# A change to a kernel

A Trainium2 kernel in raw Bass. Each change is traced through the code before it is run; then its result is given, and at the end why.

## The inputs

From the reference program:

~~~python
D_MODEL = 1024
BATCH = 1
SEQ = 512
DEPTH = 1
EPS = 1e-6
D_FF = 2816
MLA_HEADS = 8
QK_NOPE = 64
QK_ROPE = 32
V_DIM = 64
Q_LORA = 384
KV_LORA = 256
ROPE_THETA = 10000.0
DIL_PATTERNS = ((128, 1), (512, 4), (2048, 16))
DIL_GROUPS = len(DIL_PATTERNS)
DIL_HEADS_PER_GROUP = 8
DIL_HEADS = DIL_GROUPS * DIL_HEADS_PER_GROUP
DIL_HEAD_DIM = 64
MAX_DIL = max(r for _, r in DIL_PATTERNS)
NUM_BUCKETS = 32
MAX_DISTANCE = 2048
BLK = 128
MLA_WIDTH = MLA_HEADS * V_DIM
DIL_WIDTH = DIL_HEADS_PER_GROUP * DIL_HEAD_DIM
IN_SIZES = (Q_LORA, KV_LORA, QK_ROPE,
            DIL_HEADS * DIL_HEAD_DIM, DIL_HEADS * DIL_HEAD_DIM, DIL_HEADS * DIL_HEAD_DIM,
            D_MODEL, D_MODEL)
D_IN = int(sum(IN_SIZES))
IN_OFFSETS = tuple(int(v) for v in np.cumsum(IN_SIZES)[:-1])
NEG_INF = -1e30
kernel_name = "hybrid_mla_dilated_gated_macaron"
_drawn_inputs = setup_inputs
def setup_inputs(seed: int = 0) -> dict:
    key = jax.random.key(seed)
    ks = jax.random.split(key, 24)
    def w(k, shape, fan_in):
        return jax.random.normal(k, shape, jnp.float32) * (fan_in ** -0.5)
    def gain(k, shape):
        return 1.0 + 0.02 * jax.random.normal(k, shape, jnp.float32)
    x = jax.random.normal(ks[0], (BATCH, SEQ, D_MODEL), jnp.float32)
    offset = jax.random.randint(ks[1], (BATCH, 1), 0, 4096, dtype=jnp.int32)
    positions = offset + jnp.arange(SEQ, dtype=jnp.int32)[None, :]
    L = DEPTH
    return {
        "x": x,
        "positions": positions,
        "rel_bias": 0.5 * jax.random.normal(ks[2], (NUM_BUCKETS, DIL_HEADS), jnp.float32),
        "norm_final": gain(ks[3], (D_MODEL,)),
        "ffn1_norm": gain(ks[4], (L, D_MODEL)),
        "ffn1_w_gate": w(ks[5], (L, D_MODEL, D_FF), D_MODEL),
        "ffn1_w_up": w(ks[6], (L, D_MODEL, D_FF), D_MODEL),
        "ffn1_w_down": w(ks[7], (L, D_FF, D_MODEL), D_FF),
        "mix_norm": gain(ks[8], (L, D_MODEL)),
        "w_in": w(ks[9], (L, D_MODEL, D_IN), D_MODEL),
        "b_gate": 0.01 * jax.random.normal(ks[10], (L, 2 * D_MODEL), jnp.float32),
        "q_norm": gain(ks[11], (L, Q_LORA)),
        "w_uq": w(ks[12], (L, Q_LORA, MLA_HEADS * (QK_NOPE + QK_ROPE)), Q_LORA),
        "kv_norm": gain(ks[13], (L, KV_LORA)),
        "w_ukv": w(ks[14], (L, KV_LORA, MLA_HEADS * (QK_NOPE + V_DIM)), KV_LORA),
        "w_br_mla": w(ks[15], (L, MLA_WIDTH, D_MODEL), MLA_WIDTH),
        "w_br_dil": w(ks[16], (L, DIL_WIDTH, D_MODEL), DIL_WIDTH),
        "w_out": w(ks[17], (L, D_MODEL, D_MODEL), D_MODEL),
        "ffn2_norm": gain(ks[18], (L, D_MODEL)),
        "ffn2_w_gate": w(ks[19], (L, D_MODEL, D_FF), D_MODEL),
        "ffn2_w_up": w(ks[20], (L, D_MODEL, D_FF), D_MODEL),
        "ffn2_w_down": w(ks[21], (L, D_FF, D_MODEL), D_FF),
    }
def setup_inputs(seed=0):
    import zlib
    import numpy as np
    out = dict(_drawn_inputs(seed))
    spreads = {}
    factors = {'norm_final': 8.997,
     'ffn1_norm': 6.653,
     'mix_norm': 8.0,
     'b_gate': 64.0,
     'q_norm': 8.0,
     'kv_norm': 8.0,
     'ffn2_norm': 20.25}
    for name, (base, spread) in spreads.items():
        noise = np.random.default_rng([zlib.crc32(name.encode()), seed]).standard_normal(out[name].shape)
        drawn = base * np.exp(spread * noise) if base else spread * noise
        out[name] = __import__('jax').numpy.asarray(drawn.astype(out[name].dtype))
    for name, factor in factors.items():
        out[name] = (out[name] * factor).astype(out[name].dtype)
    return out
~~~

## The kernel

This version passes the check below. Parts that the changes do not touch are left out, as marked.

~~~python
import math
from contextlib import ExitStack
import concourse.bass as bass
import numpy as np
from concourse import mybir
F32 = mybir.dt.float32
F32R = mybir.dt.float32r
I32 = mybir.dt.int32
ALU = mybir.AluOpType
ACT = mybir.ActivationFunctionType
AX = mybir.AxisListType
P = 128
SEQ = 512
BLOCKS = SEQ // P
D_MODEL = 1024
KM = D_MODEL // P
# ... lines 17 to 19 left out
MLA_HEADS, QK_NOPE, QK_ROPE, V_DIM = 8, 64, 32, 64
QK_DIM = QK_NOPE + QK_ROPE
Q_LORA, KV_LORA = 384, 256
KQ, KKV = Q_LORA // P, KV_LORA // P
# ... lines 24 to 46 left out
TILES = 8
# ... lines 48 to 50 left out
LORA_TILES = KQ + KKV
WARM_UP = 6
UP_BANKS = 4
# ... lines 54 to 56 left out
PIECES = {}
# ... lines 58 to 65 left out
        PIECES[name], CHUNKS[name] = n, c
# ... lines 67 to 123 left out
def decoder_layer(nc, x_t, positions, rel_bias, gains_in, tables, onehot_in, mask_in, ffn, w_latent, w_lora_up,
# ... lines 125 to 138 left out
    with ctx:
        x = sb("x", [P, KM, SEQ])
        act_hi = sb("act_hi", [P, KM, SEQ], F32R)
        act_lo = sb("act_lo", [P, KM, SEQ], F32R)
# ... lines 143 to 148 left out
        rstd = sb("rstd", [P, SEQ])
        sumsq = sb("sumsq", [P, SEQ])
        square = sb("square", [P, SEQ])
        work = sb("work", [P, 4, SEQ])
        rope = sb("rope", [P, SEQ])
# ... lines 154 to 179 left out
        sumsq_kv = shared("sumsq_kv", [P, SEQ])
        rstd_q = shared("rstd_q", [P, SEQ])
        rstd_kv = shared("rstd_kv", [P, SEQ])
        rope_q = shared("rope_q", [P, SEQ])
        rotated = shared("rotated", [P, SEQ])
        mla_q = shared("mla_q", [P, 2, SEQ])
        mla_k = shared("mla_k", [P, 2, SEQ])
# ... lines 187 to 204 left out
        bank = [ctx.enter_context(nc.psum_tensor(f"bank{i}", [P, SEQ], F32)) for i in range(8)]
        raw_loaded = [sem(f"raw_loaded{i}") for i in range(RAW)]
        hi_ready, lo_ready = sem("hi_ready"), sem("lo_ready")
        piece_done = sem("piece_done")
        inner_done, chunk_taken = sem("inner_done"), sem("chunk_taken")
# ... lines 210 to 220 left out
        own = sem("own")
# ... lines 222 to 233 left out
        def load(sp, s, d, source, tiles):
            if s >= RAW:
                sp.wait_ge(lo_ready, s + d - (RAW - 1))
            sp.dma_start(raw[:, s % RAW, 0:tiles * P], source).then_inc(raw_loaded[s % RAW], 16)
        def split_hi(act, s, d, tiles):
            act.wait_ge(raw_loaded[s % RAW], 16 * (s // RAW + 1) + 16 // RAW * d)
            if s >= SPLIT:
                act.wait_ge(piece_done, s + d - (SPLIT - 1))
            nc.scalar.activation(w_hi[:, s % SPLIT, 0:tiles * P], raw[:, s % RAW, 0:tiles * P],
                                 ACT.Copy).then_inc(hi_ready, 1)
        def split_lo(dve, s, d, tiles):
            dve.wait_ge(hi_ready, s + d + 1)
            nc.vector.tensor_tensor(w_lo[:, s % SPLIT, 0:tiles * P], raw[:, s % RAW, 0:tiles * P],
                                    w_hi[:, s % SPLIT, 0:tiles * P].bitcast(F32),
                                    ALU.subtract).then_inc(lo_ready, 1)
        def multiply(s, tiles, out, hi, lo, start=True, stop=True, before=None):
            last = None
            for k, t in enumerate(tiles):
                if before is not None:
                    before(k)
                a = w_hi[:, s % SPLIT, t * P:(t + 1) * P]
                b = w_lo[:, s % SPLIT, t * P:(t + 1) * P]
                first, end = start and k == 0, stop and k == len(tiles) - 1
                nc.tensor.matmul(out, a, hi(k), start=first, stop=False)
                nc.tensor.matmul(out, a, lo(k), start=False, stop=False)
                last = nc.tensor.matmul(out, b, hi(k), start=False, stop=end)
            return last
        def free_chunk(pe, c, banks=2):
            pe.wait_ge(chunk_taken, c + 1 - banks)
        block = ctx.enter_context(nc.Block())
        @block.sync
        def _(sp):
            def load_up_turn(f, turn, i):
                for q in range(4):
                    if f == 0 and turn == 0 and q == 0:
                        continue
                    source = ffn[f][q % 2][bass.ds(2 * (turn + i) + q // 2, 1)]
# ... lines 271 to 299 left out
            with sp.Fori(0, PAIRS) as i:
                for q in range(10):
                    load(sp, PIECES["dil"] + q, 12 * i, w_dil[bass.ds(i, 1), q].rearrange("a p n -> p (a n)"), TILES)
                last_gate = w_dil[bass.ds(i, 1), 10].rearrange("a p n -> p (a n)")
                for part in range(2):
                    load(sp, PIECES["dil"] + 10 + part, 12 * i, last_gate[:, part * HALF * P:(part + 1) * HALF * P], HALF)
            for phase, source in (("merge", w_branches), ("out", w_out)):
                with sp.Fori(0, KM // 4) as i:
                    for q in range(4):
                        load(sp, PIECES[phase] + q, 4 * i, source[bass.ds(4 * i + q, 1)].rearrange("a p n -> p (a n)"), TILES)
# ... lines 310 to 315 left out
        def _(pool):
            pool.dma_start(position_i[QK_NOPE:P, :], positions.to_broadcast([P - QK_NOPE, SEQ])).then_inc(position_loaded, 16)
# ... lines 318 to 327 left out
            for g, width in enumerate((2 * P, P, P)):
                source = bass.AP(skew.tensor, T5_AT[g] + P - 1,
                                 [[T5_END, P], [P * (T5_END + 1), GROUP_HEADS], [1, width]])
                table = bias0[:, :, :] if g == 0 else bias12[:, g - 1, :, :]
                pool.dma_start(table, source).then_inc(bias_loaded, 16)
        @block.tensor
        def _(pe):
            def norm(k, source, out):
                pe.wait_ge(const_loaded, 16)
                pe.wait_ge(sumsq_added, k)
                nc.tensor.matmul(out, ones, source, start=True, stop=True).then_inc(norm_full, 1)
            def up_turn(f, turn, i, first=False):
                for q in range(4):
                    s = PIECES[f"up{f + 1}"] + 4 * turn + q
                    c = CHUNKS[f"up{f + 1}"] + 4 * turn + q
                    if c >= UP_BANKS:
                        free_chunk(pe, c + 4 * i, UP_BANKS)
                    pe.wait_ge(lo_ready, s + 4 * i + 1)
                    def act_chunk(k):
                        pe.wait_ge(act_split, (0, 2 * KM + KQ + KKV)[f] + k + 1)
                    multiply(s, range(TILES), bank[c % UP_BANKS][:, :], lambda k: act_hi[:, k, :],
                             lambda k: act_lo[:, k, :], before=act_chunk if first and q == 0 else None).then_inc(piece_done, 1)
                    if first and q == (1, 0)[f]:
                        norm((KM, 3 * KM + KQ + KKV)[f], sumsq[:, :], bank[7][:, :])
# ... lines 352 to 358 left out
            def down_turn(f, turn, i):
                for m in range(4):
                    c = CHUNKS[f"down{f + 1}"] + 4 * turn + m
                    free_chunk(pe, c + 4 * i)
                    for part, (a, b) in enumerate(DOWN_PARTS):
                        s = PIECES[f"down{f + 1}"] + 12 * turn + 3 * m + part
                        pe.wait_ge(lo_ready, s + 12 * i + 1)
                        pe.wait_ge(hid_split, KF * f + b)
                        multiply(s, range(b - a), bank[c % 2][:, :], lambda k: hid_hi[:, a + k, :],
                                 lambda k: hid_lo[:, a + k, :], start=part == 0, stop=part == 2).then_inc(piece_done, 1)
            def ffn_products(f):
                up_turn(f, 0, 0, first=True)
                with pe.Fori(0, KF // 2 - 1) as i:
                    up_turn(f, 1, i)
                with pe.Fori(0, 2) as i:
                    down_turn(f, 0, i)
            def project(s, d, c, bank_of, before=None):
                free_chunk(pe, c)
                pe.wait_ge(lo_ready, s + d + 1)
                multiply(s, range(TILES), bank_of, lambda k: act_hi[:, k, :], lambda k: act_lo[:, k, :],
                         before=before).then_inc(piece_done, 1)
            pe.wait_ge(zeros_ready, 1)
            for _ in range(WARM_UP):
                nc.tensor.matmul(bank[7][:, :], work[:, 0, 0:P], work[:, 0, :], start=True, stop=True)
            ffn_products(0)
            for q in range(6):
                c = CHUNKS["latent"] + q
# ... lines 386 to 398 stand in the diff
                for part, tiles in enumerate((range(KQ, LORA_TILES), range(KQ))):
                    free_chunk(pe, c + part + 6 * i)
                    base = tiles[0]
                    multiply(s, tiles, bank[(c + part) % 2][:, :], lambda k: lat_hi[:, base + k, :],
                             lambda k: lat_lo[:, base + k, :]).then_inc(piece_done if part else inner_done, 1)
            def turn_values(h, i):
                unit = 4 * h
                for b in range(BLOCKS):
                    last = nc.tensor.transpose(bank[5 + unit % 2][:, b * V_DIM:(b + 1) * V_DIM],
                                               mla_vt[QK_NOPE:P, b * P:(b + 1) * P], ident[QK_NOPE:P, QK_NOPE:P])
                last.then_inc(turned, 1)
            def score(h, i):
                pe.wait_ge(head_ready, h + 2 * i + 1)
                for b, (out, diagonal) in enumerate(((bank[2][:, 0:P], bank[2][:, 0:P]),
                                                     (bank[3][:, 0:2 * P], bank[3][:, P:2 * P]),
                                                     (bank[2][:, P:SEQ], bank[2][:, 3 * P:SEQ]),
                                                     (bank[4][:, :], bank[4][:, 3 * P:SEQ]))):
                    nc.tensor.matmul(out, mla_q[0:QK_DIM, h % 2, b * P:(b + 1) * P],
                                     mla_k[0:QK_DIM, h % 2, 0:(b + 1) * P], start=True, stop=False, skip_group_check=True)
# ... lines 418 to 443 left out
            def attention(h, i, s, d):
# ... lines 445 to 450 left out
                if h < MLA_HEADS - 1:
                    lora(s, d, h + 1, i)
                    c = gate_chunk(h)
                    project(s + 1, d, c + 6 * i, bank[c % 2][:, :], turn_early)
# ... lines 455 to 459 left out
            s = PIECES["mla"]
            pe.wait_ge(mask_ready, 2)
            pe.wait_ge(act_split, 2 * KM + KQ + KKV)
            lora(s, 0, 0, 0)
            project(s + 1, 0, gate_chunk(-1), bank[gate_chunk(-1) % 2][:, :])
# ... lines 465 to 469 left out
            def tokens(g, b):
                return slice(b * P, (b + 1) * P) if g == 0 else slice(b, SEQ, BLOCKS)
            def dil_score(g, i):
                for e in range(2):
# ... lines 474 to 476 left out
                    rows = slice(HEAD_DIM * e, HEAD_DIM * (e + 1))
                    one, two = (bank[2], bank[3]) if e == 0 else (bank[4], bank[7])
                    for b in range(BLOCKS):
                        if g == 0:
                            out = (one[:, 0:P], one[:, P:3 * P], two[:, 0:2 * P], two[:, 2 * P:SEQ])[b]
                            keys = slice(max(b - 1, 0) * P, (b + 1) * P)
# ... lines 483 to 523 left out
            with pe.Fori(0, PAIRS) as i:
                s, d, c, e = PIECES["dil"], 12 * i, CHUNKS["dil"], 11 * i
                def dil_project(q):
                    free_chunk(pe, c + e + max(q, 1))
                    pe.wait_ge(lo_ready, s + d + q + 1)
                    multiply(s + q, range(TILES), bank[(c + q) % 2][:, :], lambda k: act_hi[:, k, :],
                             lambda k: act_lo[:, k, :]).then_inc(piece_done, 1)
                def last_gate(part):
                    if part == 0:
                        free_chunk(pe, c + e + 10)
                    pe.wait_ge(lo_ready, s + d + 10 + part + 1)
                    base = part * HALF
                    multiply(s + 10 + part, range(HALF), bank[(c + 10) % 2][:, :], lambda k: act_hi[:, base + k, :],
                             lambda k: act_lo[:, base + k, :], start=part == 0, stop=part == 1).then_inc(piece_done, 1)
# ... lines 538 to 541 left out
                pe.wait_ge(chunk_taken, c + e + 2)
# ... lines 543 to 545 left out
                pe.wait_ge(chunk_taken, c + e + 4)
# ... lines 547 to 549 left out
                pe.wait_ge(chunk_taken, c + e + 6)
                dil_score(2, i)
                dil_project(7)
                pe.wait_ge(chunk_taken, c + e + 7)
                turn_dil_values(0, i)
                dil_project(8)
                pe.wait_ge(chunk_taken, c + e + 8)
# ... lines 557 to 567 left out
                pe.wait_ge(chunk_taken, c + e + 9)
# ... lines 569 to 579 left out
            with pe.Fori(0, KM // 4) as i:
                for q in range(4):
                    s, c = PIECES["merge"] + q, CHUNKS["merge"] + 2 * q
                    pe.wait_ge(lo_ready, s + 4 * i + 1)
                    for branch in range(2):
                        base = branch * PAIRS
                        free_chunk(pe, c + branch + 8 * i)
                        last = multiply(s, range(base, base + PAIRS), bank[branch][:, :], lambda k: act_hi[:, base + k, :],
                                        lambda k: act_lo[:, base + k, :],
                                        before=(lambda k: pe.wait_ge(mixed_split, base + k + 1)) if q == 0 else None)
                        last.then_inc(piece_done if branch else inner_done, 1)
            with pe.Fori(0, KM // 4) as i:
                for q in range(4):
                    s, c = PIECES["out"] + q, CHUNKS["out"] + q
                    free_chunk(pe, c + 4 * i)
                    pe.wait_ge(lo_ready, s + 4 * i + 1)
                    multiply(s, range(TILES), bank[c % 2][:, :], lambda k: merged_hi[:, k, :], lambda k: merged_lo[:, k, :],
                             before=(lambda k: pe.wait_ge(merged_split, k + 1)) if q == 0 else None).then_inc(piece_done, 1)
            ffn_products(1)
            norm(4 * KM + KQ + KKV, sumsq[:, :], bank[7][:, :])
        @block.scalar
        def _(act):
            act.dma_start(gains[:, :], gains_in).then_inc(gains_loaded, 16)
            act.dma_start(const[:, C_FREQ:C_END], tables[:, C_FREQ:C_END]).then_inc(scalars_loaded, 16)
            def round_scaled(source, gain, hi):
                act.wait_ge(gains_loaded, 16)
                nc.scalar.activation(hi, source, ACT.Copy, scale=gain).then_inc(act_rounded, 1)
            def round_chunk(k, source, gain, hi):
                if hi is not None:
                    round_scaled(source, gain, hi)
# ... lines 610 to 612 left out
                nc.scalar.activation(square[:, :], source, ACT.Square).then_inc(squared, 1)
# ... lines 614 to 618 left out
            def split_first(q, s, d, step):
                for n in SPLIT_FIRST[q] if s > q else SPLIT_AT_START[q]:
                    split_hi(act, s - q + n, d, TILES)
                if q == 0:
                    step()
            def up_turn(f, turn, i, first=False):
                for q in range(4):
                    s = PIECES[f"up{f + 1}"] + 4 * turn + q
                    c = CHUNKS[f"up{f + 1}"] + 4 * turn + q
                    if first:
                        split_first(q, s, 4 * i, lambda: root((0, 4)[f], bank[7][:, :], D_MODEL, square[:, :]))
                    else:
                        split_hi(act, s + 1, 4 * i, TILES)
                    j = 2 * turn + q // 2
                    act.wait_ge(chunk_taken, c + 4 * i + 1)
                    act.wait_ge(gains_loaded, 16)
                    if q % 2 == 0:
                        nc.scalar.activation(work[:, 1, :], work[:, 0, :], ACT.Silu).then_inc(silu_ready, 1)
                    else:
                        nc.scalar.activation(hid_hi[:, bass.ds(2 * i + j, 1), :],
                                             work[:, 3:4, :], ACT.Copy).then_inc(hid_rounded, 1)
            def down_turn(f, turn, i, gain, final):
                for m in range(4):
                    for part in range(3):
                        s = PIECES[f"down{f + 1}"] + 12 * turn + 3 * m + part
                        if not (final and m == 3 and part == 2):
                            following = DOWN_PARTS[(part + 1) % 3]
                            split_hi(act, s + 1, 12 * i, following[1] - following[0])
                    act.wait_ge(chunk_taken, CHUNKS[f"down{f + 1}"] + 4 * turn + m + 4 * i + 1)
                    k = 4 * turn + m
                    chunk = bass.ds(4 * i + k, 1)
                    before = (KM, 3 * KM + KQ + KKV)[f]
                    if gain is None:
                        round_chunk(4 * i + k + before, x[:, chunk, :], None, None)
                    else:
                        round_chunk(4 * i + k + before, x[:, chunk, :], gains[:, bass.ds(4 * i + k + gain, 1)],
                                    act_hi[:, chunk, :])
            for k in range(KM):
                act.wait_ge(x_loaded[k], 16)
                round_scaled(x[:, k, :], gains[:, G_FFN1 + k:G_FFN1 + k + 1], act_hi[:, k, :])
                if k == 0:
                    split_hi(act, 0, 0, TILES)
            split_hi(act, 1, 0, TILES)
            for k in range(KM):
                if k >= 2:
                    act.wait_ge(sumsq_added, k - 1)
                nc.scalar.activation(first_squares[k % 2], x[:, k, :], ACT.Square).then_inc(squared, 1)
                if k == 3:
                    split_hi(act, 2, 0, TILES)
            nc.scalar.mul(half_bias[:, :], gains[:, G_BIAS:G_BIAS + 2 * KM], 0.5).then_inc(setup_act, 1)
            up_turn(0, 0, 0, first=True)
            with act.Fori(0, KF // 2 - 1) as i:
                up_turn(0, 1, i)
            act.wait_ge(angle_ready, 1)
            nc.scalar.activation(rope[QK_NOPE:P, :], rope[QK_NOPE:P, :], ACT.Sin,
                                 scale=const[QK_NOPE:P, C_SIGN:C_SIGN + 1]).then_inc(setup_act, 1)
            with act.Fori(0, 2) as i:
                down_turn(0, 0, i, G_MIX, False)
            for q in range(6):
# ... lines 678 to 687 stand in the diff
                if n is not None:
                    act.wait_ge(chunk_taken, CHUNKS["latent"] + q + 1)
                    round_chunk(2 * KM + q, work[:, q % 2, :], gains[:, G_Q + n:G_Q + n + 1], lat_hi[:, n, :])
                if q == 0:
# ... lines 692 to 698 stand in the diff
                act.wait_ge(setup_act, 1)
                nc.scalar.activation(gates[:, bass.ds(k, 1), :], work[:, 0:1, :], ACT.Tanh,
                                     bias=half_bias[:, bass.ds(k, 1)], scale=0.5).then_inc(gate_ready, 1)
            def take_values(h, i):
                act.wait_ge(turned, 4 * h + 8 * i + 1)
                nc.scalar.copy(mla_v[:, :, :].rearrange("p b n -> p (b n)"),
                               bank[5 + (4 * h) % 2][:, 0:BLOCKS * V_DIM]).then_inc(turned_taken, 1)
            def exponentials(h, i):
                for b, source in enumerate((bank[2][:, 0:P], bank[3][:, 0:2 * P], bank[2][:, P:SEQ], bank[4][:, :])):
                    if b == 0:
                        act.wait_ge(mla_max, h + 2 * i + 1)
                    row = b * (b + 1) // 2
                    nc.scalar.activation(mla_p[:, row * P:(row + b + 1) * P], source, ACT.Exp,
                                         bias=mla_stats[:, 1, b:b + 1], scale=MLA_SCALE,
                                         accum_out=mla_stats[:, 2, b:b + 1]).then_inc(mla_exp, 1)
            def take_probs(h, i):
# ... lines 715 to 721 left out
            def attention(h, i, s, d, following):
                take_values(h, i)
                exponentials(h, i)
                if following[0]:
                    split_hi(act, s + 2, d, following[0])
# ... lines 727 to 729 left out
                if following[1]:
                    split_hi(act, s + 3, d, following[1])
            s = PIECES["mla"]
            split_hi(act, s + 2, 0, LORA_TILES)
            gate_tanh(gate_chunk(-1), 0)
            split_hi(act, s + 3, 0, TILES)
            with act.Fori(0, PAIRS - 1) as i:
                attention(0, i, s + 2, 4 * i, (LORA_TILES, TILES))
                attention(1, i, s + 4, 4 * i, (LORA_TILES, TILES))
# ... lines 739 to 758 left out
            with act.Fori(0, PAIRS) as i:
                s, d, c, e = PIECES["dil"], 12 * i, CHUNKS["dil"], 11 * i
                for q in range(10):
                    split_hi(act, s + q + 1, d, HALF if q == 9 else TILES)
# ... lines 763 to 769 left out
                split_hi(act, s + 11, d, HALF)
                gate_tanh(c + e + 9, MLA_HEADS + 2 * i)
                for unit in range(8):
                    take_dil_probs(unit, i)
                    if unit == 4:
                        split_hi(act, s + 12, d, TILES)
                gate_tanh(c + e + 10, MLA_HEADS + 2 * i + 1)
            act.wait_ge(piece_done, PIECES["merge"])
            for k in range(2 * PAIRS):
                act.wait_ge(mixed_taken, k + 1)
                nc.scalar.copy(act_hi[:, k, :], mixed[:, k, :]).then_inc(mixed_rounded, 1)
            with act.Fori(0, KM // 4) as i:
                for q in range(4):
                    split_hi(act, PIECES["merge"] + q + 1, 4 * i, TILES)
                    act.wait_ge(merge_ready, q + 4 * i + 1)
                    act.wait_ge(gains_loaded, 16)
                    nc.scalar.copy(merged_hi[:, bass.ds(4 * i + q, 1), :], work[:, 2:3, :]).then_inc(merged_rounded, 1)
            for k in range(KM):
                split_hi(act, PIECES["out"] + k + 1, 0, TILES)
                act.wait_ge(chunk_taken, CHUNKS["out"] + k + 1)
# ... lines 790 to 797 left out
        def _(dve):
            count = {"before": 0, "turn": 0, "earlier": 0, "per": 0}
            def one():
                count["turn"] += 1
                return 1
# ... lines 803 to 809 left out
            def split_scaled(k, source, gain, hi, lo):
                dve.wait_ge(act_rounded, k + 1)
                nc.vector.scalar_tensor_tensor(out=lo, in0=source, scalar=gain, in1=hi.bitcast(F32),
                                               op0=ALU.mult, op1=ALU.subtract).then_inc(act_split, 1)
            def split_chunk(k, source, gain, hi, lo, sums, first):
# ... lines 815 to 817 left out
                if first:
                    nc.vector.tensor_copy(sums, square[:, :]).then_inc(sumsq_added, 1)
                else:
                    dve.wait_ge(sumsq_added, k)
                    nc.vector.tensor_tensor(sums, sums, square[:, :], ALU.add).then_inc(sumsq_added, 1)
            def reciprocal_root(n, root, out):
                dve.wait_ge(root_ready, n + 1)
                nc.vector.reciprocal(out, root).then_inc(rstd_ready, 1)
                dve.wait_ge(rstd_ready, n + 1)
# ... lines 827 to 831 left out
            def rotation_angles(q):
                rows = slice(QK_NOPE, P)
                a, n = rope[rows, :], turns[rows, :]
                def less_turns(part):
                    dve.wait_ge(own, so_far())
                    nc.vector.scalar_tensor_tensor(out=a, in0=n, scalar=-part, in1=a, op0=ALU.mult,
                                                   op1=ALU.add).then_inc(own, one())
                if q == 0:
                    dve.wait_ge(position_loaded, 16)
                    dve.wait_ge(scalars_loaded, 16)
                    nc.vector.tensor_copy(n, position_i[rows, :]).then_inc(own, one())
                    dve.wait_ge(own, so_far())
                    nc.vector.tensor_scalar(a, n, const[rows, C_FREQ:C_FREQ + 1], None, ALU.mult).then_inc(own, one())
                elif q == 1:
                    dve.wait_ge(own, so_far())
                    nc.vector.tensor_scalar(n, a, 1.0 / (2 * math.pi), const[rows, C_TURN:C_TURN + 1],
                                            ALU.mult, ALU.add).then_inc(own, one())
                    for magic in (1.5 * 2 ** 23, -1.5 * 2 ** 23):
                        dve.wait_ge(own, so_far())
                        nc.vector.tensor_scalar(n, n, magic, None, ALU.add).then_inc(own, one())
# ... lines 852 to 854 left out
                else:
                    dve.wait_ge(own, so_far())
                    nc.vector.tensor_scalar(a, a, const[rows, C_PHASE:C_PHASE + 1], None, ALU.add).then_inc(own, one())
# ... lines 858 to 866 left out
            def up_turn(f, turn, i, first=False, rotate=False):
                for q in range(4):
                    s = PIECES[f"up{f + 1}"] + 4 * turn + q
# ... lines 870 to 872 left out
                    if first:
                        split_first(q, s, 4 * i, lambda: reciprocal_root((0, 4)[f], square[:, :], rstd[:, :]))
                    else:
                        split_lo(dve, s + 1, 4 * i, TILES)
                    if q % 2 == 0:
                        dve.wait_ge(piece_done, s + 4 * i + 1)
                        nc.vector.tensor_tensor(work[:, 0, :], bank[c % UP_BANKS][:, :], rstd[:, :], ALU.mult).then_inc(chunk_taken, 1)
                    else:
                        dve.wait_ge(silu_ready, hidden + 2 * i + 1)
                        nc.vector.tensor_tensor(work[:, 2, :], work[:, 1, :], rstd[:, :], ALU.mult).then_inc(own, one())
                        dve.wait_ge(piece_done, s + 4 * i + 1)
                        dve.wait_ge(own, so_far())
                        nc.vector.tensor_tensor(work[:, 3, :], bank[c % UP_BANKS][:, :], work[:, 2, :], ALU.mult).then_inc(chunk_taken, 1)
                        chunk = bass.ds(2 * i + j, 1)
                        dve.wait_ge(chunk_taken, CHUNKS[f"up{f + 1}"] + 4 * turn + q + 4 * i + 1)
                        dve.wait_ge(hid_rounded, hidden + 2 * i + 1)
                        nc.vector.tensor_tensor(hid_lo[:, chunk, :], work[:, 3:4, :], hid_hi[:, chunk, :].bitcast(F32),
# ... lines 890 to 894 left out
            def down_turn(f, turn, i, gain, final):
                for m in range(4):
                    for part in range(3):
                        s = PIECES[f"down{f + 1}"] + 12 * turn + 3 * m + part
                        if not (final and m == 3 and part == 2):
                            following = DOWN_PARTS[(part + 1) % 3]
                            split_lo(dve, s + 1, 12 * i, following[1] - following[0])
# ... lines 902 to 904 left out
                    dve.wait_ge(piece_done, s + 12 * i + 1)
                    nc.vector.scalar_tensor_tensor(out=x[:, chunk, :], in0=bank[c % 2][:, :].rearrange("p (a n) -> p a n", a=1),
                                                   scalar=0.5, in1=x[:, chunk, :],
                                                   op0=ALU.mult, op1=ALU.add).then_inc(chunk_taken, 1)
                    dve.wait_ge(chunk_taken, c + 4 * i + 1)
                    before = (KM, 3 * KM + KQ + KKV)[f]
                    hi, lo, g = None, None, None
                    if gain is not None:
                        hi, lo, g = act_hi[:, chunk, :], act_lo[:, chunk, :], gains[:, bass.ds(4 * i + k + gain, 1)]
                    split_chunk(4 * i + k + before, x[:, chunk, :], g, hi, lo, sumsq[:, :], False)
            def clear_sums():
                nc.vector.memset(sumsq[:, :], 0.0).then_inc(own, one())
                dve.wait_ge(own, so_far())
            def gate_take(p, parity, before):
                dve.wait_ge(piece_done, p)
                if before is not None:
                    dve.wait_ge(gate_ready, before)
                nc.vector.tensor_tensor(work[:, 0, :], bank[parity][:, :], rstd[:, :], ALU.mult).then_inc(chunk_taken, 1)
            nc.vector.memset(work[:, 0, :], 0.0).then_inc(zeros_ready, 1)
            for k in range(KM):
                split_scaled(k, x[:, k, :], gains[:, G_FFN1 + k:G_FFN1 + k + 1], act_hi[:, k, :], act_lo[:, k, :])
                if k == 0:
                    split_lo(dve, 0, 0, TILES)
            split_lo(dve, 1, 0, TILES)
            for k in range(KM):
                dve.wait_ge(squared, k + 1)
                if k == 0:
                    nc.vector.tensor_copy(sumsq[:, :], first_squares[0]).then_inc(sumsq_added, 1)
                else:
                    dve.wait_ge(sumsq_added, k)
                    nc.vector.tensor_tensor(sumsq[:, :], sumsq[:, :], first_squares[k % 2], ALU.add).then_inc(sumsq_added, 1)
                if k == 3:
                    split_lo(dve, 2, 0, TILES)
            up_turn(0, 0, 0, first=True)
            up_turn(0, 1, 0, rotate=True)
            with dve.Fori(0, UP_SAFE) as i:
                enter_loop(i, 2)
                up_turn(0, 2, i)
            leave_loop(UP_SAFE)
            dve.wait_ge(skew_stored, 16)
            with dve.Fori(0, KF // 2 - 2 - UP_SAFE) as i:
                enter_loop(i, 2)
                up_turn(0, 2 + UP_SAFE, i)
            leave_loop(KF // 2 - 2 - UP_SAFE)
            clear_sums()
# ... lines 950 to 981 stand in the diff
                dve.wait_ge(own, so_far())
                nc.vector.tensor_copy(mla_k[low, 1, :], mla_k[low, 0, :]).then_inc(own, one())
                dve.wait_ge(own, so_far())
            def take_query(h, i, parity):
                low, high = slice(QK_NOPE, QK_DIM), slice(QK_DIM, P)
                out = mla_q[:, h % 2, :]
                nc.vector.tensor_tensor(out[0:QK_NOPE, :], bank[parity][0:QK_NOPE, :], rstd_q[0:QK_NOPE, :], ALU.mult)
                nc.vector.tensor_tensor(out[low, :], bank[parity][low, :], rope_q[low, :], ALU.mult)
                if h:
                    dve.wait_ge(head_ready, h + 2 * i)
                nc.vector.tensor_tensor(rotated[low, :], bank[parity][high, :], rope_q[high, :], ALU.mult)\
                  .then_inc(chunk_taken, 1)
            def add_rotated(h, c):
                low = slice(QK_NOPE, QK_DIM)
                dve.wait_ge(chunk_taken, c)
                out = mla_q[low, h % 2, :]
                nc.vector.tensor_tensor(out, out, rotated[low, :], ALU.add).then_inc(head_ready, 1)
            def take_key_value(h, parity):
                nc.vector.tensor_tensor(mla_k[0:QK_NOPE, h % 2, :], bank[parity][0:QK_NOPE, :], rstd_kv[0:QK_NOPE, :], ALU.mult)
                nc.vector.tensor_tensor(mla_vt[QK_NOPE:P, :], bank[parity][QK_NOPE:P, :], rstd_kv[QK_NOPE:P, :], ALU.mult)\
                  .then_inc(chunk_taken, 1)
            def maxima(h, i):
                dve.wait_ge(mla_scores, h + 2 * i + 1)
                for b, source in enumerate((bank[2][:, 0:P], bank[3][:, 0:2 * P], bank[2][:, P:SEQ], bank[4][:, :])):
                    last = nc.vector.tensor_reduce(mla_stats[:, 0, b:b + 1], source, AX.X, ALU.max)
                last.then_inc(own, one())
                dve.wait_ge(own, so_far())
                nc.vector.tensor_scalar(mla_stats[:, 1, :], mla_stats[:, 0, :], -MLA_SCALE, None, ALU.mult).then_inc(mla_max, 1)
            def normalize(h, i):
                dve.wait_ge(mla_exp, 4 * h + 8 * i + 4)
                nc.vector.reciprocal(mla_stats[:, 3, :], mla_stats[:, 2, :]).then_inc(own, one())
                dve.wait_ge(own, so_far())
                for b in range(BLOCKS):
                    row = b * (b + 1) // 2
                    p = mla_p[:, row * P:(row + b + 1) * P]
                    nc.vector.tensor_scalar(p, p, mla_stats[:, 3, b:b + 1], None, ALU.mult).then_inc(mla_scaled, 1)
            def take_mixed(k, units, source):
                dve.wait_ge(pv_done, units)
                nc.vector.tensor_copy(mixed[:, bass.ds(k, 1), :], source.rearrange("p (a n) -> p a n", a=1)).then_inc(mixed_taken, 1)
            def take_lora(s, d, h, i, between=None):
                c = first_chunk(h)
                dve.wait_ge(inner_done, h + 2 * i + 1)
                take_key_value(h, c % 2)
                if between is not None:
                    between()
                dve.wait_ge(piece_done, s + d + 1)
                take_query(h, i, (c + 1) % 2)
                add_rotated(h, c + 6 * i + 2)
            def attention(h, i, s, d, following):
                maxima(h, i)
                if h < MLA_HEADS - 1:
                    take_lora(s, d, h + 1, i, lambda: normalize(h, i))
                    split_lo(dve, s + 2, d, following[0])
                    gate_take(s + d + 2, gate_chunk(h) % 2, h + 1 + 2 * i)
                    if following[1]:
                        split_lo(dve, s + 3, d, following[1])
                else:
                    normalize(h, i)
# ... lines 1040 to 1046 stand in the diff
            with dve.Fori(0, PAIRS - 1) as i:
                enter_loop(i, 2 * 2)
                attention(0, i, s + 2, 4 * i, (LORA_TILES, TILES))
                attention(1, i, s + 4, 4 * i, (LORA_TILES, TILES))
            leave_loop(PAIRS - 1)
            attention(MLA_HEADS - 2, 0, s + 2 * MLA_HEADS - 2, 0, (TILES, 0))
            attention(MLA_HEADS - 1, 0, None, 0, (0, 0))
            def dil_maxima(g, i):
                dve.wait_ge(bias_loaded, 16 * GROUPS)
                for e in range(2):
                    dve.wait_ge(dil_scores, 2 * g + e + 6 * i + 1)
                    one, two = (bank[2], bank[3]) if e == 0 else (bank[4], bank[7])
                    head = bass.ds(2 * i + e, 1)
                    def biased(out, source, bias):
                        return nc.vector.scalar_tensor_tensor(out=out, in0=source, scalar=DIL_SCALE, in1=bias,
                                                              op0=ALU.mult, op1=ALU.add)
                    p = dil_p[:, e, :]
                    if g == 0:
                        biased(p[:, 0:P].rearrange("p (a n) -> p a n", a=1), one[:, 0:P].rearrange("p (a n) -> p a n", a=1),
                               bias0[:, head, P:2 * P])
                        biased(p[:, P:3 * P].rearrange("p (a n) -> p a n", a=1),
                               one[:, P:3 * P].rearrange("p (a n) -> p a n", a=1), bias0[:, head, :])
# ... lines 1069 to 1073 left out
                    else:
                        first = (3 + 4 * g) * P
                        view = p[:, first:first + SEQ].rearrange("p (a n) -> p a n", a=BLOCKS)
                        last = biased(view, one[:, :].rearrange("p (a n) -> p a n", a=BLOCKS),
# ... lines 1078 to 1085 left out
            def take_projection(out, s, d, parity):
                dve.wait_ge(piece_done, s + d + 1)
                nc.vector.tensor_tensor(out, bank[parity][:, :], rstd[:, :], ALU.mult).then_inc(chunk_taken, 1)
            def group_weights(i):
# ... lines 1090 to 1092 left out
                for at, n, mask in ((0, 8, div), (64, 16, mod)):
                    size = n * 8
                    view = "p (r k e) -> p r k e"
                    nc.vector.tensor_tensor(
                        moved[:, at:at + size].rearrange(view, k=BLOCKS, e=2),
                        bank[7][:, at:at + size].rearrange(view, k=BLOCKS, e=2),
                        mask.rearrange("p (a k e) -> p a k e", a=1, e=1).to_broadcast([P, n, BLOCKS, 2]), ALU.mult).then_inc(own, one())
                dve.wait_ge(own, so_far())
                for t in range(2):
                    for e in range(2):
                        source = moved[:, 0:64].rearrange("p (a t k e) -> p t e a k", a=BLOCKS, t=2, e=2)[:, t, e]
                        nc.vector.tensor_reduce(stats[:, t, 0, 1, e:8:2], source, AX.X, ALU.add)
                        for g in (1, 2):
                            source = moved[:, 64:192].rearrange("p (b t g k e) -> p t g e b k", b=BLOCKS, t=2, g=2, e=2)
                            last = nc.vector.tensor_reduce(stats[:, t, g, 0, e:8:2], source[:, t, g - 1, e], AX.X, ALU.add)
                last.then_inc(own, one())
# ... lines 1109 to 1111 left out
                nc.vector.tensor_tensor(neg_top[:, :], maxima_of[:, 0], maxima_of[:, 1], ALU.min).then_inc(own, one())
                dve.wait_ge(own, so_far())
                nc.vector.tensor_tensor(neg_top[:, :], neg_top[:, :], maxima_of[:, 2], ALU.min).then_inc(own, one())
# ... lines 1115 to 1119 left out
                nc.vector.tensor_tensor(parts.rearrange("p (g n) -> p g n", g=GROUPS), weight[:, :, :],
                                                    sums_of, ALU.mult).then_inc(own, one())
                dve.wait_ge(own, so_far())
                nc.vector.tensor_reduce(total[:, :], parts.rearrange("p (g n) -> p n g", g=GROUPS), AX.X, ALU.add).then_inc(own, one())
                dve.wait_ge(own, so_far())
                nc.vector.reciprocal(total[:, :], total[:, :]).then_inc(own, one())
                dve.wait_ge(own, so_far())
                inverse = total[:, :].rearrange("p (a n) -> p a n", a=1).to_broadcast([P, GROUPS, 4 * BLOCKS])
                nc.vector.tensor_tensor(weight[:, :, :], weight[:, :, :], inverse, ALU.mult).then_inc(own, one())
                dve.wait_ge(own, so_far())
            def scale_probs(e):
                for g, order, b, blocks, first, width in ((0, 0, 0, 1, 0, P), (0, 0, 1, 3, P, 2 * P),
# ... lines 1132 to 1135 left out
                    nc.vector.tensor_tensor(view, view, by.to_broadcast([P, blocks, width]), ALU.mult).then_inc(dil_scaled, 1)
# ... lines 1137 to 1162 left out
            with dve.Fori(0, KM // 4) as i:
                for q in range(4):
# ... lines 1165 to 1168 left out
                    nc.vector.scalar_tensor_tensor(out=work[:, 0:1, :], in0=gates[:, bass.ds(m, 1), :], scalar=1.0,
                                                   in1=bank[0][:, :].rearrange("p (a n) -> p a n", a=1),
                                                   op0=ALU.add, op1=ALU.mult).then_inc(chunk_taken, 1)
                    dve.wait_ge(piece_done, s + 4 * i + 1)
                    nc.vector.scalar_tensor_tensor(out=work[:, 1:2, :], in0=gates[:, bass.ds(m + KM, 1), :], scalar=1.0,
                                                   in1=bank[1][:, :].rearrange("p (a n) -> p a n", a=1),
                                                   op0=ALU.add, op1=ALU.mult).then_inc(chunk_taken, 1)
                    dve.wait_ge(chunk_taken, c + 8 * i + 2)
                    nc.vector.tensor_tensor(work[:, 2, :], work[:, 0, :], work[:, 1, :], ALU.add).then_inc(merge_ready, 1)
# ... lines 1178 to 1182 left out
            with dve.Fori(0, KM // 4) as i:
                for q in range(4):
# ... lines 1185 to 1187 left out
                    dve.wait_ge(piece_done, s + 4 * i + 1)
                    nc.vector.scalar_tensor_tensor(out=x[:, chunk, :], in0=bank[c % 2][:, :].rearrange("p (a n) -> p a n", a=1),
                                                   scalar=0.5, in1=x[:, chunk, :],
                                                   op0=ALU.mult, op1=ALU.add).then_inc(chunk_taken, 1)
                    dve.wait_ge(chunk_taken, c + 4 * i + 1)
# ... lines 1193 to 1203 left out
            for k in range(KM):
                nc.vector.scalar_tensor_tensor(out=x[:, k, :], in0=x[:, k, :], scalar=gains[:, G_FINAL + k:G_FINAL + k + 1],
                                               in1=rstd[:, :], op0=ALU.mult, op1=ALU.mult).then_inc(y_ready, 1)
# ... lines 1207 to 1212 left out
def kernel(**inputs):
# ... lines 1214 to 1254 left out
    skew = nc.dram_tensor("skew", (GROUP_HEADS, P * (T5_END + 1)), F32, kind="Internal").ap()
# ... lines 1256 to 1262 left out
~~~

## The check

Each version is built for the chip and then run in the instruction-level simulator with its race detector on. The run must end, and the outputs must be finite and agree with the reference within bounds. A version can fail by a data race, a semaphore race, a deadlock, NaN or inf, wrong values, a read of memory that it has not written, or a refusal by the build. The simulator fills memory that was never written with NaN and refuses most reads of bytes that still belong to an earlier tile.

## Change 1, to the kernel above

~~~diff
--- before.py
+++ after.py
@@ -386,13 +386,15 @@
                 def before(k):
                     if q == 0:
                         pe.wait_ge(act_split, KM + k + 1)
-                    if q == 5 and k == 4:
-                        norm(2 * KM + KQ + KKV, sumsq[:, :], bank[7][:, :])
-                project(PIECES["latent"] + q, 0, c, bank[c % 2][:, :], before)
+                    if q == 3 and k == 4:
+                        norm(2 * KM + KKV, sumsq_kv[:, :], bank[4][:, :])
+                free_chunk(pe, c, UP_BANKS)
+                pe.wait_ge(lo_ready, PIECES["latent"] + q + 1)
+                multiply(PIECES["latent"] + q, range(TILES), bank[c % UP_BANKS][:, :], lambda k: act_hi[:, k, :],
+                         lambda k: act_lo[:, k, :], before=before).then_inc(piece_done, 1)
                 if q == 0:
                     norm(2 * KM, sumsq[:, :], bank[7][:, :])
-                if q == 2:
-                    norm(2 * KM + KKV, sumsq_kv[:, :], bank[4][:, :])
+            norm(2 * KM + KQ + KKV, sumsq[:, :], bank[7][:, :])
             def lora(s, d, h, i):
                 pe.wait_ge(lo_ready, s + d + 1)
                 c = first_chunk(h)
@@ -678,10 +680,10 @@
                 s = PIECES["latent"] + q
                 if q == 0:
                     split_hi(act, s + 1, 0, TILES)
+                split_hi(act, s + 2, 0, LORA_TILES if q == 4 else TILES)
                 if q == 5:
                     act.wait_ge(sumsq_added, 2 * KM + KQ + KKV)
                     root(3, bank[7][:, :], Q_LORA, square[:, :])
-                split_hi(act, s + 2, 0, LORA_TILES if q == 4 else TILES)
                 if q == 0:
                     root(1, bank[7][:, :], D_MODEL, square[:, :])
                 n = LATENTS[q]
@@ -692,7 +694,7 @@
                     act.wait_ge(const_loaded, 16)
                     nc.scalar.copy(mask_ident[:, :], ident).then_inc(mask_ready, 1)
                     nc.scalar.copy(mask_causal[:, :], causal).then_inc(mask_ready, 1)
-                if q == 3:
+                if q == 2:
                     root(2, bank[4][:, :], KV_LORA, sumsq_kv[:, :])
             def gate_tanh(c, k):
                 act.wait_ge(chunk_taken, c + 1)
@@ -950,32 +952,35 @@
             with dve.Fori(0, 2) as i:
                 down_turn(0, 0, i, G_MIX, False)
             s, c = PIECES["latent"], CHUNKS["latent"]
+            low, high = slice(QK_NOPE, QK_DIM), slice(QK_DIM, P)
             split_lo(dve, s + 1, 0, TILES)
             for q in range(5):
-                split_lo(dve, s + q + 2, 0, LORA_TILES if q == 4 else TILES)
+                if q != 1:
+                    split_lo(dve, s + q + 2, 0, LORA_TILES if q == 4 else TILES)
                 if q == 0:
                     reciprocal_root(1, square[:, :], rstd[:, :])
+                    split_lo(dve, s + 3, 0, TILES)
                 dve.wait_ge(piece_done, s + q + 1)
                 n = LATENTS[q]
                 latent = work[:, q % 2, :]
-                nc.vector.tensor_tensor(latent, bank[(c + q) % 2][:, :], rstd[:, :], ALU.mult).then_inc(chunk_taken, 1)
+                nc.vector.tensor_tensor(latent, bank[(c + q) % UP_BANKS][:, :], rstd[:, :], ALU.mult).then_inc(chunk_taken, 1)
                 dve.wait_ge(chunk_taken, c + q + 1)
                 split_chunk(2 * KM + q, latent, gains[:, G_Q + n:G_Q + n + 1], lat_hi[:, n, :],
                             lat_lo[:, n, :], sumsq[:, :] if n < KQ else sumsq_kv[:, :], n in (0, KQ))
-                if q == 3:
+                if q == 2:
+                    nc.vector.tensor_tensor(work[low, 2, :], rope[low, :], rstd[low, :], ALU.mult).then_inc(own, one())
+                    nc.vector.tensor_tensor(work[high, 2, :], rope[high, :], rstd[high, :], ALU.mult).then_inc(own, one())
                     reciprocal_root(2, sumsq_kv[:, :], rstd_kv[:, :])
-            low, high = slice(QK_NOPE, QK_DIM), slice(QK_DIM, P)
-            nc.vector.tensor_tensor(work[low, 2, :], rope[low, :], rstd[low, :], ALU.mult).then_inc(own, one())
-            nc.vector.tensor_tensor(work[high, 2, :], rope[high, :], rstd[high, :], ALU.mult).then_inc(own, one())
-            reciprocal_root(3, square[:, :], rstd_q[:, :])
-            nc.vector.tensor_tensor(rope_q[QK_NOPE:P, :], rope[QK_NOPE:P, :], rstd_q[QK_NOPE:P, :], ALU.mult).then_inc(own, one())
+            source = bank[(c + 5) % UP_BANKS]
             dve.wait_ge(piece_done, s + 6)
             dve.wait_ge(own, so_far())
-            nc.vector.tensor_tensor(mla_k[low, 0, :], bank[(c + 5) % 2][low, :], work[low, 2, :], ALU.mult).then_inc(own, one())
-            nc.vector.tensor_tensor(rotated[low, :], bank[(c + 5) % 2][high, :], work[high, 2, :], ALU.mult)\
-              .then_inc(chunk_taken, 1)
+            nc.vector.tensor_tensor(mla_k[low, 0, :], source[low, :], work[low, 2, :], ALU.mult).then_inc(own, one())
+            nc.vector.tensor_tensor(rotated[low, :], source[high, :], work[high, 2, :], ALU.mult).then_inc(chunk_taken, 1)
             split_lo(dve, s + 7, 0, TILES)
-            def add_rotary_key():
+            def query_norm_and_rotary_key():
+                reciprocal_root(3, square[:, :], rstd_q[:, :])
+                nc.vector.tensor_tensor(rope_q[QK_NOPE:P, :], rope[QK_NOPE:P, :], rstd_q[QK_NOPE:P, :],
+                                        ALU.mult).then_inc(own, one())
                 dve.wait_ge(chunk_taken, c + 6)
                 dve.wait_ge(own, so_far())
                 nc.vector.tensor_tensor(mla_k[low, 0, :], mla_k[low, 0, :], rotated[low, :], ALU.add).then_inc(own, one())
@@ -1040,7 +1045,7 @@
                 if h % 2:
                     take_mixed(h // 2 + i, 3 * h + 3 + 6 * i, bank[7][:, :])
             s = PIECES["mla"]
-            take_lora(s, 0, 0, 0, add_rotary_key)
+            take_lora(s, 0, 0, 0, query_norm_and_rotary_key)
             split_lo(dve, s + 2, 0, LORA_TILES)
             gate_take(s + 2, gate_chunk(-1) % 2, None)
             split_lo(dve, s + 3, 0, TILES)
~~~

### Trace

1. The hunks, in order.
- PE latent loop: `bank[c % 2]` through `project` becomes `bank[c % UP_BANKS]`, with `free_chunk(pe, c, UP_BANKS)`. The KV norm (bank 4) moves from after q=2 into q=3 at k=4. The query norm (bank 7) moves from q=5, k=4 to after the loop.
- ACT: `split_hi(act, s + 2, ...)` now comes before the q=5 root. It touches w_hi and hi_ready.
- ACT: `root(2, bank[4], ...)` moves from the end of q=3 to the end of q=2.
- DVE: the q=1 split is dropped and `split_lo(dve, s + 3, 0, TILES)` is added at q=0 after `reciprocal_root(1, ...)`. Latent reads use `bank[(c + q) % UP_BANKS]`. The work[:, 2, :] products and `reciprocal_root(2, ...)` move to q=2. `reciprocal_root(3, ...)` and rope_q move into the callback.
- DVE: `take_lora` receives the renamed callback.

2. Numbers. D_FF is 2816, so KF = 22. up1 has one turn plus KF//2 - 1 = 10 turns of four pieces: 44 pieces and 44 chunks. down1 has 2 turns × 4 chunks = 8 chunks and 24 pieces. If the tables are laid out in program order, latent starts at piece 68 and chunk 52. The tables are left out, so the symbols L = PIECES["latent"] and C = CHUNKS["latent"] carry the argument, with 68 and 52 as illustration.

3. Banks for chunks 52 to 57 under modulo 4 are 0, 1, 2, 3, 0, 1. Question: can chunk 52 overwrite bank 0 while chunk 50 of down1, also bank 0, is still being read? `free_chunk(pe, 52, 4)` waits only for chunk_taken >= 49, which does not cover chunk 50. The next wait is `pe.wait_ge(lo_ready, PIECES["latent"] + q + 1)`, that is lo_ready >= 69. The DVE performs split_lo of piece 68 in `down_turn` at m=3, part=2. For m=2 it had already taken chunk 50 and passed `dve.wait_ge(chunk_taken, c + 4 * i + 1)`. Hence lo_ready = 69 follows the completed read of chunk 50, and bank 0 is ordered.

4. Chunk 53 in bank 1 follows chunk 51 in bank 1. During q=0, k=7 the PE waits for act_split >= KM + 8 = 16. The DVE posts that count only after waiting on the completed take of chunk 51. This is ordered as well. Chunks 54 and 55 enter banks 2 and 3, last used by up1 chunks 42 and 43, taken long before. Chunk 56 waits for chunk_taken >= 53 and chunk 57 for >= 54, which cover chunks 52 and 53.

5. Next the ACT queue at latent q=0 after the change: `split_hi(act, s + 1, 0, TILES)` (piece L+1), `split_hi(act, s + 2, ...)` (piece L+2), `root(1, bank[7][:, :], ...)`, then for a non-None `n`: `act.wait_ge(chunk_taken, CHUNKS["latent"] + q + 1)`, `round_chunk(2 * KM + q, ...)`, and the mask copies. LATENTS is left out, but the DVE indexes `gains[:, G_Q + n:G_Q + n + 1]` for q 0 to 4, so LATENTS[0] is an integer and the wait is present. Piece L+3 is split by ACT only at q=1 (s = L+1, s + 2 = L+3).

6. hi_ready values. ACT splits piece L as the last split of `down_turn`, since final is False, so hi_ready is L+1 entering the phase. After the two q=0 splits it is L+3. The next increment, to L+4, lies behind the wait for chunk_taken >= C+1.

7. The DVE queue at q=0, with s fixed at L. `split_lo(dve, s + 1, 0, TILES)` needs hi_ready >= L+2: met. `split_lo(dve, s + q + 2, ...)` needs hi_ready >= L+3: met. `reciprocal_root(1, ...)` needs root_ready >= 2, which ACT supplies from root(1) once the PE has issued `norm(2 * KM, ...)`. The PE gets there, because act_split = 16 and sumsq_added = 16 were supplied by down_turn. Then comes the added `split_lo(dve, s + 3, 0, TILES)`, whose first line is `dve.wait_ge(hi_ready, s + d + 1)`, here L+4 (72).

8. Question: who raises hi_ready to L+4 (72)? Only ACT's q=1 split, which follows ACT's wait for chunk_taken >= C+1 (53). Who raises chunk_taken to C+1? Only the DVE's `nc.vector.tensor_tensor(latent, bank[(c + q) % UP_BANKS][:, :], rstd[:, :], ALU.mult).then_inc(chunk_taken, 1)`, which comes after the added split_lo in the DVE's own stream. ACT waits for DVE and DVE waits for ACT.

9. Could chunk_taken already be C+1 or more? The DVE's following `dve.wait_ge(chunk_taken, c + q + 1)` is the wait that its own q=0 take satisfies, so C is the count before it: 44 takes in up1 plus 8 in down1 = 52. Could ACT have split further ahead? In down_turn it splits `s + 1` per part, ending at L, and the latent loop resumes at L+1 without a gap. No spare increment exists. The Trainium skill's overview of the architecture gives each engine its own instruction stream, synchronized only through semaphores, and its PSUM page calls the ScalarE and VectorE queues strict FIFO, so neither engine can step past its wait.

10. Before the change the L+3 split stood at DVE q=1, after the q=0 take. ACT could then pass its chunk_taken wait, round, and split L+3. The move up across the take creates the cycle; it does not depend on timing or on the omitted value of SPLIT.

11. The PE at that moment: it can finish pieces L, L+1 and L+2, since lo_ready reaches L+3. For q=2, `free_chunk` wants chunk_taken >= 51: met. For q=3 it needs lo_ready >= L+4, which the DVE never posts, so the PE stops too. It runs into banks 0, 1 and 2 without any read in flight.

12. Remaining places, briefly. The KV norm in q=3 waits for sumsq_added >= 18, reached by DVE at q=1, and ACT's root(2) at the end of q=2 needs that norm. The PE issues it inside chunk 55, whose piece L+3 is split before ACT reaches root(2). No second cycle appears there. The final norm waits for sumsq_added = 21, from DVE q=4, and ACT's q=5 root matches. The callback runs reciprocal_root(3) after `take_key_value` and before `take_query`, so rstd_q and rope_q are written before their reads. `work[:, 2, :]` is written at q=2, while latents alternate over work 0 and 1, so those slots do not meet. The new bank operands remain fp32 PSUM reads with one PSUM input each, and are legal.

13. Weighing. The bank rotation closes through lo_ready and act_split, and nothing before the latent phase changed. The one fault is the wait cycle of steps 7 to 9: DVE at hi_ready >= L+4, ACT at chunk_taken >= C+1. It is met on every schedule at the first latent chunk, before any output exists. The forecast is a deadlock.

Verdict before the run: it deadlocks (chance of passing: 2 in 100).

### Result

The version deadlocked.

~~~text
DeadlockException: Deadlock detected!
simulate(): machine quiescent with 31 timeline(s) still parked — deadlock:
  core 0 I-1352: parked on SemWait { wait: SyncWait { sync_type: semaphore, id: 105, ant_name: Some("lo_ready"), wait_mode: sem_ge_imm, wait_value: Some(72), wait_reg: None }, receive_overhead_ns: 29 }
  core 0 I-231: parked on SemWait { wait: SyncWait { sync_type: semaphore, id: 105, ant_name: Some("lo_ready"), wait_mode: sem_ge_imm, wait_value: Some(72), wait_reg: None }, receive_overhead_ns: 0 }
  core 0 I-3543: parked on SemWait { wait: SyncWait { sync_type: semaphore, id: 108, ant_name: Some("chunk_taken"), wait_mode: sem_ge_imm, wait_value: Some(53), wait_reg: None }, receive_overhead_ns: 4 }
  core 0 I-4842: parked on SemWait { wait: SyncWait { sync_type: semaphore, id: 104, ant_name: Some("hi_ready"), wait_mode: sem_ge_imm, wait_value: Some(72), wait_reg: None }, receive_overhead_ns: 7 }
~~~

## Trying a fix

Steps 7 to 9 found it: the DVE's `hi_ready` 72 is the added q=0 split, ACT's `chunk_taken` 53 its q=0 wait, and `lo_ready` 72 is the PE's q=3 wait. Piece L+3 must be split after the q=0 take; the loop's q=1 place supplies that.

~~~diff
--- before.py
+++ after.py
@@ -956,9 +956,7 @@
             split_lo(dve, s + 1, 0, TILES)
             for q in range(5):
-                if q != 1:
-                    split_lo(dve, s + q + 2, 0, LORA_TILES if q == 4 else TILES)
+                split_lo(dve, s + q + 2, 0, LORA_TILES if q == 4 else TILES)
                 if q == 0:
                     reciprocal_root(1, square[:, :], rstd[:, :])
-                    split_lo(dve, s + 3, 0, TILES)
                 dve.wait_ge(piece_done, s + q + 1)
                 n = LATENTS[q]
~~~

The DVE takes chunk C before it waits for `hi_ready` L+4, so ACT passes `chunk_taken` 53 and splits L+3. Each piece is still split once, in order. The moved KV norm needs L+3, posted at q=1, before `root(2, ...)`; the query norm needs `sumsq_added` 21, posted at q=4. Four-bank rotation returns to banks 0 and 1 for the lora chunks, whose frees cover it. The left-out shared storage and root body remain the risk. Chance of passing: 88 in 100.

The patched version passed the check.

The run confirms that the deadlock is gone and that nothing was hidden behind it; the patched version was not run on a chip. The patch cures the cycle and adds no order, but gives up the early low split of piece L+3. The cause's "must be split after the q=0 take" is too strong: ACT's high split could instead move ahead of its q=0 `chunk_taken` wait, subject to the left-out `SPLIT`.

## Why change 1 failed

The deciding rule comes from the code: each increment must be reachable without the wait that it serves having passed. Before the change the q=0 take preceded the DVE's split of L+3, which protected these lines. The Trainium skill's PSUM page makes the ScalarE and VectorE queues strict FIFO, and its hang guide lists unsatisfiable semaphore waits as a cause, so a chip would hang too (not run).

The trace in hindsight. The forecast of a deadlock was right. Steps 7 to 9 decided it and hold.

Step 2 assumed that the left-out `PIECES` and `CHUNKS` tables follow program order, and the printed waits bear that out. Step 5 inferred from the DVE's indexing that the left-out `LATENTS[0]` is not None; the parked wait for 53 confirms it. Step 11's stopped PE fits a parked `lo_ready` wait for 72; the other such wait is likely the SP's `load`, whose `RAW` is left out. The bank rotation and the moved norms of steps 3, 4 and 12 remain in the patched version, which passed.

To carry over. When a wait is moved ahead of an increment in one engine's stream, as here a split ahead of a take, check that what the wait needs does not sit, directly or through other engines, behind a wait for that increment. Write out the engines' streams with the semaphore counts side by side.
